# A change to a kernel

A Trainium2 kernel in raw Bass. Each change is traced through the code before it is run; then its result is given, and at the end why.

## The inputs

From the reference program:

~~~python
D_MODEL = 1024
BATCH = 1
SEQ = 256
DEPTH = 1
DEC_BATCH = 1
DEC_SEQ = 1024
PAST_LEN = 512
GRID_W = 64
D_CONV = 512
CONV_WIDTH = 31
N_HEADS_NA = 8
HEAD_DIM = 64
D_ATTN = N_HEADS_NA * HEAD_DIM
NA_ROWS_MAX = 8
NA_COLS = 16
N_EXPERTS = 16
D_EXPERT = 2048
EC_CAPACITY = 2
N_MOD = 6
EPS = 1e-6
D_IN = 2 * D_CONV + 3 * D_ATTN + 2 * D_MODEL
kernel_name = "hybrid_conformer_natten_ec_diffusion_step"
_drawn_inputs = setup_inputs
def setup_inputs(seed: int = 0) -> dict:
    key = jax.random.key(seed)
    ks = jax.random.split(key, 24)
    def nrm(k, shape, scale):
        return jax.random.normal(k, shape, jnp.float32) * scale
    L = DEPTH
    return {
        'x_prompt': nrm(ks[0], (BATCH, SEQ, D_MODEL), 1.0),
        'x_sample': nrm(ks[1], (DEC_BATCH, DEC_SEQ, D_MODEL), 1.0),
        'cache_ctx_k': nrm(ks[2], (DEC_BATCH, L, PAST_LEN, N_HEADS_NA, HEAD_DIM), 1.0),
        'cache_ctx_v': nrm(ks[3], (DEC_BATCH, L, PAST_LEN, N_HEADS_NA, HEAD_DIM), 1.0),
        'c': nrm(ks[4], (DEC_BATCH, D_MODEL), 1.0),
        'c_ctx': nrm(ks[5], (D_MODEL,), 1.0),
        'w_ada': nrm(ks[6], (L, D_MODEL, N_MOD * D_MODEL), 0.5 * D_MODEL ** -0.5),
        'b_ada': nrm(ks[7], (L, N_MOD * D_MODEL), 0.02),
        'norm1_g': 1.0 + nrm(ks[8], (L, D_MODEL), 0.02),
        'w_in': nrm(ks[9], (L, D_MODEL, D_IN), D_MODEL ** -0.5),
        'conv_dw_w': nrm(ks[10], (L, CONV_WIDTH, D_CONV), CONV_WIDTH ** -0.5),
        'conv_dw_b': nrm(ks[11], (L, D_CONV), 0.02),
        'conv_ln_g': 1.0 + nrm(ks[12], (L, D_CONV), 0.02),
        'conv_ln_b': nrm(ks[13], (L, D_CONV), 0.02),
        'w_conv_pw': nrm(ks[14], (L, D_CONV, D_MODEL), D_CONV ** -0.5),
        'na_rpb': nrm(ks[15], (L, N_HEADS_NA, 2 * NA_ROWS_MAX - 1, 2 * NA_COLS - 1), 0.1),
        'w_attn_o': nrm(ks[16], (L, D_ATTN, D_MODEL), D_ATTN ** -0.5),
        'w_out': nrm(ks[17], (L, D_MODEL, D_MODEL), D_MODEL ** -0.5),
        'norm2_g': 1.0 + nrm(ks[18], (L, D_MODEL), 0.02),
        'w_router': nrm(ks[19], (L, D_MODEL, N_EXPERTS), D_MODEL ** -0.5),
        'w_gate_e': nrm(ks[20], (L, N_EXPERTS, D_MODEL, D_EXPERT), D_MODEL ** -0.5),
        'w_up_e': nrm(ks[21], (L, N_EXPERTS, D_MODEL, D_EXPERT), D_MODEL ** -0.5),
        'w_down_e': nrm(ks[22], (L, N_EXPERTS, D_EXPERT, D_MODEL), D_EXPERT ** -0.5),
        'final_g': 1.0 + nrm(ks[23], (D_MODEL,), 0.02),
    }
def setup_inputs(seed=0):
    import zlib
    import numpy as np
    out = dict(_drawn_inputs(seed))
    spreads = {}
    factors = {'cache_ctx_k': 6.553,
     'cache_ctx_v': 5.582,
     'norm1_g': 3.104,
     'conv_dw_b': 8.0,
     'conv_ln_g': 8.0,
     'conv_ln_b': 8.0,
     'na_rpb': 174.183,
     'norm2_g': 7.209,
     'final_g': 23.729}
    for name, (base, spread) in spreads.items():
        noise = np.random.default_rng([zlib.crc32(name.encode()), seed]).standard_normal(out[name].shape)
        drawn = base * np.exp(spread * noise) if base else spread * noise
        out[name] = __import__('jax').numpy.asarray(drawn.astype(out[name].dtype))
    for name, factor in factors.items():
        out[name] = (out[name] * factor).astype(out[name].dtype)
    return out
~~~

## The kernel

This version passes the check below. Parts that the changes do not touch are left out, as marked.

~~~python
from contextlib import ExitStack
import numpy as np
import concourse.bass as bass
from concourse import mybir
ALU = mybir.AluOpType
ACT = mybir.ActivationFunctionType
F32 = mybir.dt.float32
U32 = mybir.dt.uint32
AX_X = mybir.AxisListType.X
ds = bass.ds
P = 128
D = 1024
KD = D // P
TS, TP = 1024, 256
T = TS + TP
NT = T // P
GRID_W = 64
ROWS = TS // GRID_W
PAST = 512
DC = 512
KC = DC // P
TAPS = 31
PAD = TAPS // 2
DH = 64
HEADS = 8
NE = 16
DE = 2048
KE = DE // P
CAP_S, CAP_P = 2 * TS // NE, 2 * TP // NE
CAP = CAP_S + CAP_P
EPS = 1e-6
MASKED = -1e30
RPB_R, RPB_C = 15, 31
SLOTS = 14
TOK = [(0, 512), (512, 512), (1024, 256)]
GLU_W = TS + TP + 4 * PAD
GLU_AT = [PAD, PAD + 512, TS + 3 * PAD]
CONV_W = GLU_W - 2 * PAD
CONV_AT = [0, 512, TS + 2 * PAD]
PAIRS = []
# ... lines 41 to 44 left out
def window_masks():
    q = np.arange(P) % GRID_W
    start = np.clip(q - 8, 0, GRID_W - 16)[:, None]
    kc = np.arange(GRID_W)[None, :]
    col = np.where((kc >= start) & (kc < start + 16), 0.0, MASKED).astype(np.float32)
    m = np.repeat(col[:, None, :], 10, axis=1)
    m[GRID_W:, 1, :] = MASKED
    m[:GRID_W, 9, :] = MASKED
    return np.ascontiguousarray(m)
def backbone(nc, A, O):
    ctx = ExitStack()
    with ctx:
        def sem(name):
            return ctx.enter_context(nc.semaphore(name))
        arena = ctx.enter_context(nc.sbuf_tensor("arena", [P, 53120], F32))
        def at(off, *dims):
            n = int(np.prod(dims))
            v = arena[:, off:off + n]
            if len(dims) == 1:
                return v
            names = "abcd"[:len(dims)]
            return v.rearrange(f"p ({' '.join(names)}) -> p {' '.join(names)}",
                               **{k: d for k, d in zip(names, dims)})
        bank = [ctx.enter_context(nc.psum_tensor(f"bank{i}", [P, 512], F32)) for i in range(8)]
        HT, CONV, GLU = 0, 10240, 15480
        Q, K, V = 21400, 26520, 31640
        R = 36760
        hT = at(HT, KD, T)
        conv = at(CONV, KC, CONV_W)
        glu = at(GLU, KC, GLU_W)
        qT = at(Q, KC, T)
# ... lines 76 to 86 left out
        S = at(R + 4096, 2, 576)
        Pr = at(R + 5248, 2, 1088)
        PT = at(R + 7424, 2, 1152)
        qz = at(R + 9728, 4, P)
        kraw = at(R + 4096, PAST // P, DC)
        kst = at(R + 6144, 2, DC)
        merged = at(K, KD, T)
        wm = [at(R + 3072 * i, 24, P) for i in range(2)]
        gs = at(R + 6144, 2, 2, 512)
        mt = at(R + 8192, 2, 2, 512)
        wo = at(HT, KD, D)
        x1 = at(R, NT, D)
        g1row = at(20480, 2, D)
        mt6 = at(22528, 2, 512)
        h2T = at(K, KD, T)
        slot = [at(4096 * i, 16, 256) for i in range(6)]
# ... lines 103 to 112 left out
        C = R + 10240
        def const(*dims):
            nonlocal C
            v = at(C, *dims)
            C += int(np.prod(dims))
            return v
# ... lines 119 to 128 left out
        marks = const(16)
# ... lines 130 to 136 left out
        GP = 2 * 32 + NE
        vals, valsR, idxu = const(P), const(P), const(P)
        idxf, idxfR = const(P), const(P)
        half_off = const(1)
        rows, dwr = at(C, P), at(C + P, DC)
        modrow = at(C + P + DC, 2, 256)
        braw = at(C, 2, SLOTS, GRID_W)
        mask = at(C + 2 * SLOTS * GRID_W, 10, GRID_W)
        diag = at(C, 2, P)
        affT = const(T)
        work = at(C, TS // 2)
        aff80 = at(C + TS // 2, 4, GP)
        affT_scr = affT[:, 0:D]
        lgT = affT[0:NE, :]
        C += T
        assert C <= 53120, C
        CV = dict(c=0, ctx=8, n1=16, n2=24, bada=32, dwb=80, lng=84, lnb=88)
        sh1, sc1, g1c, sh2, sc2, g2c = (mod[:, 8 * i:8 * i + 8, :] for i in range(6))
        xhat = nc.dram_tensor("xhat", (T, D), F32, kind="Internal").ap()
        yacc = nc.dram_tensor("yacc", (T, D), F32, kind="Internal").ap()
        RP = 64
        NR = HEADS * RPB_R * RPB_C
        rpbp = nc.dram_tensor("rpbp", (RP + NR + RP,), F32, kind="Internal")
# ... lines 160 to 172 left out
        wm_in = [sem(f"wm_in{i}") for i in range(2)]
# ... lines 174 to 189 left out
        ln_sum, ln_mid, ln_sq, ln_var, ln_std, ln_norm, ln_done = (
            sem(n) for n in ("ln_sum", "ln_mid", "ln_sq", "ln_var", "ln_std", "ln_norm", "ln_done"))
        bias_ok, qz_ok = sem("bias_ok"), sem("qz_ok")
        s_ready, s_added, nmax_ok, p_ok = sem("s_ready"), sem("s_added"), sem("nmax_ok"), sem("p_ok")
        tg_ready, tg_act, tg_dve, o_ready, o_done = sem("tg_ready"), sem("tg_act"), sem("tg_dve"), sem("o_ready"), sem("o_done")
        m_ready, m_sig, m_done = sem("m_ready"), sem("m_sig"), sem("m_done")
        g1_diag, g1_ps, g1_ok = sem("g1_diag"), sem("g1_ps"), sem("g1_ok")
        o6_ready, o6_done, x1_ok, sq6, std6, xs6 = (sem(n) for n in ("o6_ready", "o6_done", "x1_ok", "sq6", "std6", "xs6"))
        x_in6 = sem("x_in6")
        t6_ready, t6_act, t6_dve = sem("t6_ready"), sem("t6_act"), sem("t6_dve")
        lg_ready, ex_in, ex_ok, aff_ok, aT_ready, aT_ok, topk_ok, kt_ready, kt_ok = (
            sem(n) for n in ("lg_ready", "ex_in", "ex_ok", "aff_ok", "aT_ready", "aT_ok", "topk_ok", "kt_ready", "kt_ok"))
        xhat_out, state_out, y_out = sem("xhat_out"), sem("state_out"), sem("y_out")
# ... lines 203 to 210 left out
        m_free, vv_ready, e_loc, s_part, sum_ok, rinv_ok = (sem(n) for n in ("m_free", "vv_ready", "e_loc", "s_part", "sum_ok", "rinv_ok"))
        rinv6, router, q_ok = sem("rinv6"), sem("router"), sem("q_ok")
        UNITS = []
# ... lines 214 to 217 left out
        NU = len(UNITS)
        LOCAL_UNITS = 2 * len(PAIRS)
        def blocks(u):
            qt, tok, nr, _, _ = UNITS[u]
            if nr == 0:
                return [[(b * P, P, ("v", tok // P + b)) for b in range(TP // P)]]
            g = [[(b * P, P, ("v", tok // P + b)) for b in range(4)],
                 [(576 + b * P, P, ("c", b)) for b in range(4)]]
            if nr == 9:
                g.append([(512, GRID_W, ("v", tok // P + 4))])
            return g
        GROUPS = []
        def order():
            out = [("S", 0)]
            for u in range(NU):
                if u + 1 < NU:
                    out.append(("S", u + 1))
                if u >= 1:
                    out.append(("V", u - 1))
                out.append(("T", u))
                if u >= 3 and u % 2:
                    out.append(("O", (u - 3) // 2))
            out += [("V", NU - 1), ("O", NU // 2 - 1)]
            return out
        ORDER = order()
# ... lines 243 to 247 left out
        NG = len(GROUPS)
        assert NG % 3 == 0, NG
        BY_DVE = [k == "P" and g == 0 for k, _, g in GROUPS]
        NG_DVE, NG_ACT = sum(BY_DVE), NG - sum(BY_DVE)
        def group_done_at(eng, hh, par, i):
            n = sum(x == BY_DVE[i] for x in BY_DVE[:i + 1])
            if BY_DVE[i]:
                eng.wait_ge(tg_dve, hh * (2 * NG_DVE) + (par * NG_DVE + n))
            else:
                eng.wait_ge(tg_act, hh * (2 * NG_ACT) + (par * NG_ACT + n))
        def groups_before(eng, hh, par):
            eng.wait_ge(tg_dve, hh * (2 * NG_DVE) + par * NG_DVE)
            eng.wait_ge(tg_act, hh * (2 * NG_ACT) + par * NG_ACT)
        block = ctx.enter_context(nc.Block())
        def tile_groups():
            return [(c, tc) for tc in range(3) for c in range(KD)]
        @block.sync
        def _(sp):
            def vec(name, row):
                n = int(np.prod(A[name].shape)) // P
                flat = A[name]
                while len(flat.shape) > 1:
                    flat = flat[0]
                sp.dma_start(rows[row:row + n, :], flat.rearrange("(k p) -> k p", p=P)).then_inc(rows_in, 16)
# ... lines 272 to 275 left out
            def ws_load(s, src, n0, n1):
                sp.dma_start(ws[s][:, :, 0:P], src[:, :, ds(n0, P)]).then_inc(ws_in[s], 16)
                sp.dma_start(ws[s][:, :, P:2 * P], src[:, :, ds(n1, P)]).then_inc(ws_in[s], 16)
# ... lines 279 to 308 left out
            def load_bias(hp):
                for h in range(2):
                    for half in range(2):
                        off = RP + (1 - half) * RPB_C + 15 - (GRID_W - 1)
                        src = bass.AP(rpbp, off + (2 * hp + h) * RPB_R * RPB_C,
                                      [[1, GRID_W], [RPB_C, SLOTS], [1, GRID_W]])
                        sp.dma_start(braw[64 * half:64 * half + 64, h, :, :], src).then_inc(bias_in, 16)
            sp.wait_ge(rpb_done, 48)
            sp.wait_ge(ada_copied, 26)
# ... lines 318 to 328 left out
            sp.wait_ge(o_done, 4 * NU // 2)
            sp.wait_ge(tg_act, 4 * NG_ACT)
            sp.wait_ge(tg_dve, 4 * NG_DVE)
            sp.wait_ge(state_out, 32)
            def wm_load(s, n0):
                for k0, nk, src in ((0, 8, w_in[:, :, ds(n0 + 2560, P)]), (8, 8, w_in[:, :, ds(n0 + 3584, P)]),
                                    (16, 4, w_pw[:, :, ds(n0, P)]), (20, 4, w_ao[:, :, ds(n0, P)])):
                    sp.dma_start(wm[s][:, k0:k0 + nk, :], src).then_inc(wm_in[s], 16)
            sp.wait_ge(vv_ready, 4 * NU)
            wm_load(0, 0)
            wm_load(1, P)
            with sp.Fori(0, 3) as i:
                for s in range(2):
                    sp.wait_ge(m_ready, i * 6 + 3 * (s + 1))
                    wm_load(s, i * 256 + (256 + P * s))
            sp.wait_ge(m_ready, 24)
            sp.dma_start(wo, w_out).then_inc(wo_in, 16)
            sp.wait_ge(m_done, 24)
            sp.dma_start(x1[:, 0:8, :], A["x_sample"][0].rearrange("(t p) d -> p t d", p=P)).then_inc(x_in6, 16)
            sp.dma_start(x1[:, 8:10, :], A["x_prompt"][0].rearrange("(t p) d -> p t d", p=P)).then_inc(x_in6, 16)
            def expert_load(e, c):
                s = (c + 2) % 6
                if c < 8:
                    sp.dma_start(slot[s][:, 0:8, :], w_g[e, :, :, 256 * c:256 * c + 256]).then_inc(slot_in[s], 16)
                    sp.dma_start(slot[s][:, 8:16, :], w_u[e, :, :, 256 * c:256 * c + 256]).then_inc(slot_in[s], 16)
                else:
                    n = 256 * (c - 8)
                    sp.dma_start(slot[s][:, 8:16, :], w_d[e, :, 8:16, n:n + 256]).then_inc(slot_in[s], 16)
                    sp.dma_start(slot[s][:, 0:8, :], w_d[e, :, 0:8, n:n + 256]).then_inc(slot_in[s], 16)
            for c in range(3):
                expert_load(0, c)
            def x1_store(t):
                sp.wait_ge(x1_ok, 2 * t + 2)
                sp.dma_start(yacc[P * t:P * t + P, :], x1[:, t, :]).then_inc(x1_out[t // 4], 16)
            def xhat_store(t):
                sp.wait_ge(xs6, t + 1)
                sp.dma_start(xhat[P * t:P * t + P, :], x1[:, t, :]).then_inc(xhat_out, 16)
# ... lines 366 to 378 left out
            def second_half(e):
                for c in range(6, 12):
                    sp.wait_ge(gu_ready, e * 16 + 2 * (c - 5))
                    expert_load(e, c)
# ... lines 383 to 443 left out
            def gather(e):
                pool.wait_ge(gidx_ok, e + 1)
                if not isinstance(e, int):
                    pool.wait_ge(tin_ready, e * 16)
                pool.sem_inc(pool_turn, 1)
                for i, cap in enumerate((CAP_S, CAP_P)):
                    nc.gpsimd.indirect_dma_start(
                        out=xg[0:cap, i, :], out_offset=None, in_=xhat,
                        in_offset=bass.IndirectOffsetOnAxis(ap=gidx[0:cap, i:i + 1].bitcast(U32), axis=0)).then_inc(gathered, 16)
# ... lines 453 to 466 left out
        def _(pe):
            def mm(out, lhsT, rhs, start, stop):
                return nc.tensor.matmul(out, lhsT, rhs, start=start, stop=stop)
            def tr(out, in_, n):
                return nc.tensor.transpose(out, in_, ident[0:n, 0:n])
# ... lines 472 to 479 left out
            def ada(s, b):
                for k in range(KD):
                    last = mm(bank[b][0:2, 0:256], cs[:, k, :], ws[s][:, k, :], k == 0, k == KD - 1)
                last.then_inc(ada_ready, 1)
            def ada_turn(b, n):
                pe.wait_ge(ada_row, n)
                for half in range(2):
                    last = mm(bank[b][:, 256 + 2 * half:258 + 2 * half], modrow[0:2, b - 6, P * half:P * half + P],
                              ident[0:2, 0:2], True, True)
                last.then_inc(ada_cols, 1)
            def turn(src, tc, scaled, ready, act_done, dve_done, b0):
                t0, n = TOK[tc]
                for g, (c, _) in list(enumerate(tile_groups()))[KD * tc:KD * tc + KD]:
                    if c == 0:
                        pe.wait_ge(scaled, (t0 + n) // P)
                    if g >= 4:
                        pe.wait_ge(dve_done if g % 2 else act_done, (g - 4) // 2 + 1)
                    for t in range(n // P):
                        last = tr(bank[b0 + g % 4][:, P * t:P * t + P], src[:, t0 // P + t, P * c:P * c + P], P)
                    last.then_inc(ready, 1)
# ... lines 500 to 569 left out
            SL, SC, TB, OB = (0, 1), (2, 3), (4, 5, 6), 7
            def head_pair(t, tile_of, hp):
                return t[:, ds(hp, 1), tile_of].rearrange("p a n -> p (a n)")
            with pe.Fori(0, 2) as hh:
                for par in range(2):
# ... lines 575 to 578 left out
                    for kind, u in ORDER:
                        qt, tok, nr, _, hd = UNITS[min(u, NU - 1)]
                        if kind == "S":
# ... lines 582 to 584 left out
                            if nr:
                                if u >= 1:
                                    pe.wait_ge(s_added, sl_ + u)
                                w = nr * GRID_W // 2
                                for b in range(2):
# ... lines 590 to 623 left out
                            group_done_at(pe, hh, par, gcount - 3)
                            tr(bank[TB[gcount % 3]][:, 0:P], otok[:, u % 2, :], P).then_inc(tg_ready, 1)
                            gcount += 1
                groups_before(pe, hh, 2)
            pe.wait_ge(tg_act, 4 * NG_ACT)
            pe.wait_ge(tg_dve, 4 * NG_DVE)
            with pe.Fori(0, 4) as i:
                for s in range(2):
                    pe.wait_ge(wm_in[s], i * 64 + 64)
                    for tc, (t0, n) in enumerate(TOK):
                        b = 4 * ((3 * s + tc) % 2)
                        pe.wait_ge(m_free, i * 6 + (3 * s + tc + 1))
                        for which, k0, nk, src, c0 in ((0, 0, 8, hT, t0), (1, 8, 8, hT, t0), (2, 16, 4, conv, CONV_AT[tc]), (3, 20, 4, qT, t0)):
                            for k in range(nk):
                                last = mm(bank[b + which][:, 0:n], wm[s][:, k0 + k, :], src[:, k, c0:c0 + n], k == 0, k == nk - 1)
                        last.then_inc(m_ready, 1)
            for cnd in range(2):
                for c in range(KD):
                    n = cnd * KD + c
                    pe.wait_ge(g1_diag, n + 1)
                    if c == 0:
                        pe.wait_ge(m_done, 24)
                    last = mm(bank[4 + 2 * cnd + c // 4][:, P * (c % 4):P * (c % 4) + P], ones, diag[:, n % 2, :], True, True)
                    last.then_inc(g1_ps, 1)
            pe.wait_ge(wo_in, 16)
            def out_tile(t):
                for h in range(2):
                    n = 2 * t + h
                    if n >= 4:
                        pe.wait_ge(o6_done, n - 3)
                    for k in range(KD):
                        last = mm(bank[n % 4][:, :], merged[:, k, P * t:P * t + P], wo[:, k, 512 * h:512 * h + 512], k == 0, k == KD - 1)
                    last.then_inc(o6_ready, 1)
            def router_logits(tc):
                t0, n = TOK[tc]
                pe.wait_ge(t6_act, 4 * (tc + 1))
                pe.wait_ge(t6_dve, 4 * (tc + 1))
                pe.wait_ge(o6_done, 17 + tc)
                for k in range(KD):
                    last = mm(bank[tc][0:NE, 0:n], wr[:, k, :], h2T[:, k, t0:t0 + n], k == 0, k == KD - 1)
                last.then_inc(lgT_ready, 1)
# ... lines 665 to 688 left out
            last.then_inc(kt_ready, 1)
            def gathered_in(e, before):
                pe.wait_ge(gathered, 32 * e + 32)
                if before is not None:
                    pe.wait_ge(hid_ok, before * 16 + 16)
                for c in range(KD):
                    tr(bank[4 + c // 4][:, P * (c % 4):P * (c % 4) + P], xg[:, 0, P * c:P * c + P], P).then_inc(tin_ready, 1)
                for c in range(KD):
                    tr(bank[6][:, CAP_P * c:CAP_P * c + CAP_P], xg[0:CAP_P, 1, P * c:P * c + P], CAP_P).then_inc(tin_ready, 1)
# ... lines 698 to 734 left out
        def _(act):
            A_ = nc.scalar.activation
# ... lines 737 to 739 left out
            def ada_row_copy(b, n):
                act.wait_ge(ada_ready, n)
                A_(modrow[0:2, b - 6, :], bank[b][0:2, 0:256], ACT.Copy).then_inc(ada_row, 1)
            def ada_copy(b, n, tile0):
                act.wait_ge(ada_cols, n)
                A_(modraw[:, ds(tile0, 2), :], bank[b][:, 256:260].rearrange("p (a c) -> p a c", c=2), ACT.Copy).then_inc(ada_copied, 1)
# ... lines 746 to 760 left out
            def ada_steps(tc, n, tile0):
                if tc:
                    ada_copy(5 + tc, n + tc, tile0 + 2 * (tc - 1))
                if tc < 2:
                    ada_row_copy(6 + tc, n + (tc + 1))
            def leave(dst, tc_, Ac, Bc, ready, done):
                for g, (c, tc) in enumerate(tile_groups()):
                    if g % 2 == 0 and tc == tc_:
                        t0, n = TOK[tc]
                        cnd = 1 if tc == 2 else 0
                        act.wait_ge(ready, g + 1)
                        A_(dst[:, c, t0:t0 + n], bank[4 + g % 4][:, 0:n], ACT.Identity, bias=Bc[:, c, cnd:cnd + 1],
                           scale=Ac[:, c, cnd:cnd + 1]).then_inc(done, 1)
# ... lines 774 to 801 left out
            def squares(tc):
                t0, n = TOK[tc]
                c0 = CONV_AT[tc]
                act.wait_ge(ln_mid, 4 * (tc + 1))
                A_(sq[tc % 2][:, :, 0:n], conv[:, :, c0:c0 + n], ACT.Square).then_inc(ln_sq, 1)
            def deviation(tc):
                t0, n = TOK[tc]
                act.wait_ge(ln_var, tc + 1)
                A_(rs[:, t0:t0 + n], bank[2 * tc + 1][:, 0:n], ACT.Sqrt, bias=eps, scale=1.0 / DC).then_inc(ln_std, 1)
            def cached_keys(h):
                act.wait_ge(kc_ready, h + 1)
                A_(kcT[:, h, :], bank[6 + h % 2][:, :], ACT.Copy).then_inc(kc_done, 1)
            squares(0)
            for t in range(2):
                act.wait_ge(ks_ready, t + 1)
                A_(kst[:, t, :], bank[6 + t][:, :], ACT.Copy).then_inc(ks_done, 1)
            squares(1)
            cached_keys(0)
# ... lines 820 to 834 left out
            SC, TB = (2, 3), (4, 5, 6)
# ... lines 836 to 843 left out
            with act.Fori(0, 2) as hh:
                for par in range(2):
                    hp = hh * 2 + par
                    su = hh * (2 * NU) + par * NU
                    for kind, n in plan:
                        if kind == "E":
# ... lines 850 to 857 left out
                            if nr:
                                act.wait_ge(s_added, hh * (2 * LOCAL_UNITS) + (par * LOCAL_UNITS + u + 1))
                                A_(Pr[:, u % 2, 0:nr * GRID_W], S[:, u % 2, 0:nr * GRID_W], ACT.Exp, bias=nmx[:, u % 2:u % 2 + 1],
                                   accum_out=sums[:, u % 4, 0:1]).then_inc(e_loc, 1)
# ... lines 862 to 866 left out
                        elif not BY_DVE[n]:
# ... lines 868 to 870 left out
                            if what == "O":
                                A_(qT[:, ds(hp, 1), P * m:P * m + P].rearrange("p a n -> p (a n)"), src[:, 0:P], ACT.Copy).then_inc(tg_act, 1)
                            else:
                                if m >= 2:
                                    act.wait_ge(vv_ready, su + (m - 1))
                                blk = blocks(m)[g]
                                A_(PT[0:blk[0][1], m % 2, 512 * g:512 * g + P * len(blk)], src[0:blk[0][1], 0:P * len(blk)], ACT.Copy).then_inc(tg_act, 1)
            with act.Fori(0, 4) as i:
                for s in range(2):
                    for tc, (t0, n) in enumerate(TOK):
                        m = 3 * s + tc
                        act.wait_ge(m_ready, i * 6 + (m + 1))
                        act.wait_ge(m_free, i * 6 + (m + 1))
                        for g in range(2):
                            last = A_(gs[:, m % 2, g, 0:n], bank[4 * (m % 2) + g][:, 0:n], ACT.Sigmoid)
                            last.then_inc(m_sig, 1)
            for cnd in range(2):
                for h in range(2):
                    act.wait_ge(g1_ps, 8 * cnd + 4 * h + 4)
                    A_(g1row[:, cnd, 512 * h:512 * h + 512], bank[4 + 2 * cnd + h][:, :], ACT.Copy).then_inc(g1_ok, 1)
            def norms(tc):
                t0, t1 = TOK[tc][0] // P, sum(TOK[tc]) // P
                for t in range(t0, t1):
                    act.wait_ge(x1_ok, 2 * t + 2)
                    if t:
                        act.wait_ge(sq6, t)
                    A_(affT_scr, x1[:, t, :], ACT.Square, accum_out=ss[:, t:t + 1]).then_inc(sq6, 1)
                act.wait_ge(sq6, t1)
                A_(std[:, t0:t1], ss[:, t0:t1], ACT.Sqrt, bias=eps, scale=1.0 / D).then_inc(std6, 1)
            def logits_copy(tc):
                t0, n = TOK[tc]
                act.wait_ge(lgT_ready, tc + 1)
                A_(lgT[:, t0:t0 + n], bank[tc][0:NE, 0:n], ACT.Copy).then_inc(lgT_ok, 1)
            norms(0)
            norms(1)
# ... lines 906 to 914 left out
            act.wait_ge(aT_ready, 1)
            A_(affT[0:GP, 0:TS // 2], bank[0][0:GP, :], ACT.Copy).then_inc(aT_ok, 1)
            def xe_leave(e):
                for c in range(KD):
                    act.wait_ge(tin_ready, e * 16 + (8 if c >= 0 else 0))
                    A_(xeT[:, c, 0:CAP_S], bank[4 + c // 4][:, P * (c % 4):P * (c % 4) + P], ACT.Identity,
                       bias=sh2[:, c, 0:1], scale=A2[:, c, 0:1]).then_inc(xe_act, 1)
            xe_leave(0)
            with act.Fori(0, NE) as e:
# ... lines 924 to 929 left out
                for d in range(KD):
                    act.wait_ge(y_ready, e * 8 + (d + 1))
                    A_(yT[:, d, 0:CAP_S], bank[2 + d % 2][:, 0:CAP_S], ACT.Copy, scale=g2c[:, d, 0:1])
                    A_(yT[:, d, CAP_S:CAP], bank[2 + d % 2][:, CAP_S:CAP], ACT.Copy, scale=g2c[:, d, 1:2]).then_inc(yT_ok, 1)
            for t in range(NT):
                act.wait_ge(yf_in[t], 16)
# ... lines 936 to 942 left out
        def _(dve):
            V_ = nc.vector
            steps = [0]
            def link(ins):
                steps[0] += 1
                ins.then_inc(chain, 1)
                dve.wait_ge(chain, steps[0])
            V_.memset(marks[:, 0:1], 0.0).then_inc(ada_copied, 2)
            V_.memset(marks[:, 1:2], 0.0).then_inc(u_free, 3)
            V_.memset(marks[:, 2:3], 0.0).then_inc(m_free, 2)
            V_.memset(marks[:, 8:9], 0.0).then_inc(qk_free, 3)
            dve.wait_ge(pre, 1)
            V_.tensor_copy(colv, bank[4][:, 0:92]).then_inc(colv_ok, 1)
            dve.wait_ge(pre, 2)
            V_.tensor_copy(dw, bank[5][:, 0:P].rearrange("p (k t) -> p k t", t=32)[:, :, 0:TAPS]).then_inc(dw_ok, 1)
            dve.wait_ge(colv_ok, 1)
            for t in range(NT):
# ... lines 960 to 963 left out
                V_.tensor_tensor_reduce(arena[:, R + 8192:R + 8192 + D], xin[:, t, :], xin[:, t, :], 1.0, 0.0,
                                        ALU.mult, ALU.add, ss[:, t:t + 1]).then_inc(sq1, 1)
            def bcast(col, n):
                return colv[:, col:col + n].unsqueeze(2).to_broadcast((P, n, 2))
            dve.wait_ge(std1, 1)
            link(V_.reciprocal(rstd, std))
            def scale_rows(tc):
                t0, n = TOK[tc]
                for t in range(t0 // P, (t0 + n) // P):
                    V_.tensor_scalar(xin[:, t, :], xin[:, t, :], rstd[:, t:t + 1], None, ALU.mult).then_inc(xs1, 1)
            scale_rows(0)
            for tc, (t0, n) in enumerate(TOK):
                if tc < 2:
                    scale_rows(tc + 1)
                for c in range(1, KD, 2):
                    g = KD * tc + c
                    dve.wait_ge(t1_ready, g + 1)
                    V_.tensor_copy(hT[:, c, t0:t0 + n], bank[g % 4][:, 0:n]).then_inc(t1_dve, 1)
            dve.wait_ge(ada_copied, 10)
            link(V_.tensor_tensor(mod[:, 0:16, :], modraw[:, 0:16, :], bcast(CV["bada"], 16), ALU.add))
            link(V_.scalar_tensor_tensor(out=A1, in0=sc1, scalar=1.0, in1=bcast(CV["n1"], KD), op0=ALU.add, op1=ALU.mult))
            V_.memset(marks[:, 3:4], 0.0).then_inc(mod1_ok, 1)
            dve.wait_ge(t1_dve, 12)
            for tc, (t0, n) in enumerate(TOK):
                cnd = 1 if tc == 2 else 0
                for c in range(1, KD, 2):
                    V_.tensor_scalar(hT[:, c, t0:t0 + n], hT[:, c, t0:t0 + n], A1[:, c, cnd:cnd + 1], sh1[:, c, cnd:cnd + 1],
                                     ALU.mult, ALU.add).then_inc(h_dve, 1)
            def leave(dst, tc_, Ac, Bc, ready, done):
                for g, (c, tc) in enumerate(tile_groups()):
                    if g % 2 and tc == tc_:
                        t0, n = TOK[tc]
                        cnd = 1 if tc == 2 else 0
                        dve.wait_ge(ready, g + 1)
                        V_.tensor_scalar(dst[:, c, t0:t0 + n], bank[4 + g % 4][:, 0:n], Ac[:, c, cnd:cnd + 1], Bc[:, c, cnd:cnd + 1],
                                         ALU.mult, ALU.add).then_inc(done, 1)
            dve.wait_ge(pads, 1)
            with dve.Fori(0, 2) as i:
                for jj in range(2):
                    for tc, (t0, n) in enumerate(TOK):
                        m = 3 * jj + tc
                        dve.wait_ge(sg_ok, i * 6 + (m + 1))
                        V_.tensor_tensor(glu[:, ds(i * 2 + jj, 1), GLU_AT[tc]:GLU_AT[tc] + n].rearrange("p a n -> p (a n)"),
                                         bank[2 * tc][:, 0:n], sg[:, m % 2, 0:n], ALU.mult).then_inc(u_free, 1)
            dve.wait_ge(u_free, 15)
            base = steps[0]
            with dve.Fori(0, KC) as k:
                def row(t, off, w):
                    return t[:, ds(k, 1), off:off + w].rearrange("p a n -> p (a n)")
                V_.tensor_scalar(row(conv, 0, CONV_W), row(glu, 0, CONV_W), row(dw, 0, 1),
                                 colv[:, ds(k + CV["dwb"], 1)], ALU.mult, ALU.add).then_inc(chain, 1)
                for t in range(1, TAPS):
                    dve.wait_ge(chain, k * TAPS + (base + t))
# ... lines 1017 to 1039 left out
            SL, SC, TB, OB = (0, 1), (2, 3), (4, 5, 6), 7
# ... lines 1041 to 1048 left out
            NL = 3
            base = steps[0]
            with dve.Fori(0, 2) as hh:
                for par in range(2):
# ... lines 1053 to 1056 left out
                    for kind, n in plan:
                        if kind == "M":
# ... lines 1059 to 1064 left out
                            if nr:
                                w = nr * GRID_W // 2
                                V_.tensor_reduce(mx[:, u % 2, 2:3], sc_bank[:, 0:PAST], AX_X, ALU.max).then_inc(s_part, 1)
                                for b in range(2):
                                    bt = bias[par][hd][0][:, sl - 1:sl - 1 + nr, :] if nr == 8 else bias[par][hd][1]
                                    bt = bt.rearrange("p a n -> p (a n)")[:, b * w:b * w + w]
                                    V_.tensor_tensor_reduce(S[:, u % 2, b * w:b * w + w], bank[SL[b]][:, 0:w], bt, 1.0, MASKED,
                                                            ALU.add, ALU.max, mx[:, u % 2, b:b + 1]).then_inc(s_added if b else s_part, 1)
                                dve.wait_ge(s_added, hh * (2 * LOCAL_UNITS) + (par * LOCAL_UNITS + u + 1))
                                V_.tensor_reduce(nmx[:, u % 2:u % 2 + 1], mx[:, u % 2, 0:3], AX_X, ALU.max, negate=True).then_inc(nmax_ok, 1)
                            else:
                                V_.tensor_reduce(nmx[:, u % 2:u % 2 + 1], sc_bank[:, 0:TP], AX_X, ALU.max, negate=True).then_inc(nmax_ok, 1)
                        if kind == "G":
# ... lines 1078 to 1084 left out
                            if UNITS[m][2]:
                                V_.tensor_tensor(rsum[:, m % 4:m % 4 + 1], sums[:, m % 4, 0:1], sums[:, m % 4, 1:2], ALU.add).then_inc(sum_ok, 1)
                            else:
                                V_.tensor_copy(rsum[:, m % 4:m % 4 + 1], sums[:, m % 4, 1:2]).then_inc(sum_ok, 1)
# ... lines 1089 to 1095 left out
                                dve.wait_ge(tg_ready, hh * (2 * NG) + (par * NG + GROUPS.index(("O", m - 2, 0)) + 1))
                            for hd in range(2):
                                u = n - 1 + hd
                                last = V_.tensor_scalar(otok[:, m % 2, DH * hd:DH * hd + DH], bank[OB][:, DH * hd:DH * hd + DH],
                                                        rinv[:, u % 4:u % 4 + 1], None, ALU.mult)
                            last.then_inc(o_done, 1)
            with dve.Fori(0, 4) as i:
                for s in range(2):
                    for tc, (t0, n) in enumerate(TOK):
                        m = 3 * s + tc
                        dve.wait_ge(m_sig, i * 12 + 2 * (m + 1))
                        for g in range(2):
                            last = V_.tensor_tensor(mt[:, m % 2, g, 0:n], bank[4 * (m % 2) + 2 + g][:, 0:n], gs[:, m % 2, g, 0:n],
                                                    ALU.mult)
                        last.then_inc(m_free, 1)
                        dve.wait_ge(m_free, i * 6 + (m + 3))
                        V_.tensor_tensor(merged[:, ds(i * 2 + s, 1), t0:t0 + n].rearrange("p a n -> p (a n)"),
                                         mt[:, m % 2, 0, 0:n], mt[:, m % 2, 1, 0:n], ALU.add).then_inc(m_done, 1)
            dve.wait_ge(mod2_ok, 1)
            for cnd in range(2):
                for c in range(KD):
                    n = cnd * KD + c
                    if n >= 2:
                        dve.wait_ge(g1_ps, n - 1)
                    V_.tensor_scalar(diag[:, n % 2, :], ident, g1c[:, c, cnd:cnd + 1], None, ALU.mult).then_inc(g1_diag, 1)
            dve.wait_ge(g1_ok, 4)
            dve.wait_ge(x_in6, 32)
            def residual(t):
                cnd = 0 if t < TS // P else 1
                for h in range(2):
                    n = 2 * t + h
                    dve.wait_ge(o6_ready, n + 1)
                    cols = slice(512 * h, 512 * h + 512)
                    V_.tensor_tensor(mt6[:, n % 2, :], bank[n % 4][:, :], g1row[:, cnd, cols], ALU.mult).then_inc(o6_done, 1)
                    dve.wait_ge(o6_done, n + 1)
                    V_.tensor_tensor(x1[:, t, cols], x1[:, t, cols], mt6[:, n % 2, :], ALU.add).then_inc(x1_ok, 1)
            def normalise(tc):
                t0, t1 = TOK[tc][0] // P, sum(TOK[tc]) // P
                dve.wait_ge(std6, tc + 1)
                V_.reciprocal(rstd[:, t0:t1], std[:, t0:t1]).then_inc(rinv6, 1)
                dve.wait_ge(rinv6, tc + 1)
                dve.wait_ge(x1_out[tc], 16 * (t1 - t0))
                for t in range(t0, t1):
                    V_.tensor_scalar(x1[:, t, :], x1[:, t, :], rstd[:, t:t + 1], None, ALU.mult).then_inc(xs6, 1)
            for t in range(5):
                residual(t)
# ... lines 1142 to 1152 left out
            def rlink(ins):
                rt[0] += 1
                ins.then_inc(router, 1)
                dve.wait_ge(router, rt[0])
# ... lines 1157 to 1163 left out
            rlink(V_.tensor_reduce(small[:, 0, 0:NT], lgp, AX_X, ALU.max))
            V_.tensor_tensor(lg, lgp, small[:, 0, 0:NT].unsqueeze(2).to_broadcast((P, NT, NE)), ALU.subtract).then_inc(ex_in, 1)
            dve.wait_ge(ex_ok, 1)
            rlink(V_.tensor_reduce(small[:, 1, 0:NT], aff, AX_X, ALU.add))
# ... lines 1168 to 1204 left out
            def column(dst, e, done):
                V_.tensor_copy(dst[:, 0:1], iTu[:, 0, ds(e, 1)])
                V_.tensor_copy(dst[0:CAP_P, 1:2], iTu[0:CAP_P, 1, ds(e, 1)]).then_inc(done, 1)
            def xe_leave(e):
                dve.wait_ge(tin_ready, e * 16 + 16)
                for c in range(KD):
                    V_.tensor_scalar(xeT[:, c, CAP_S:CAP], bank[6][:, CAP_P * c:CAP_P * c + CAP_P], A2[:, c, 1:2], sh2[:, c, 1:2],
                                     ALU.mult, ALU.add).then_inc(xe_dve, 1)
# ... lines 1213 to 1236 left out
_OUTS = {"y_prompt": (1, TP, D), "y_sample": (1, TS, D), "state_k": (1, 1, TP, HEADS, DH), "state_v": (1, 1, TP, HEADS, DH)}
def kernel(**inputs):
# ... lines 1239 to 1243 left out
    for name, a in dict(inputs, window_masks=window_masks()).items():
        a = np.ascontiguousarray(a)
        arrays[f"in_{name}"] = a
        ins[name] = nc.dram_tensor(f"in_{name}", a.shape, mybir.dt.from_np(a.dtype), kind="ExternalInput").ap()
    for name, shape in _OUTS.items():
        outs[name] = nc.dram_tensor(f"out_{name}", shape, F32, kind="ExternalOutput").ap()
# ... lines 1250 to 1253 left out
~~~

## The check

Each version is built for the chip and then run in the instruction-level simulator with its race detector on. The run must end, and the outputs must be finite and agree with the reference within bounds. A version can fail by a data race, a semaphore race, a deadlock, NaN or inf, wrong values, a read of memory that it has not written, or a refusal by the build. The simulator fills memory that was never written with NaN and refuses most reads of bytes that still belong to an earlier tile.

## Change 1, to the kernel above

~~~diff
--- before.py
+++ after.py
@@ -5,6 +5,7 @@
 ALU = mybir.AluOpType
 ACT = mybir.ActivationFunctionType
 F32 = mybir.dt.float32
+F32R = mybir.dt.float32r
 U32 = mybir.dt.uint32
 AX_X = mybir.AxisListType.X
 ds = bass.ds
@@ -56,6 +57,7 @@
     with ctx:
         def sem(name):
             return ctx.enter_context(nc.semaphore(name))
+        arena_at = -(-nc.sbuf_base // 32) * 32
         arena = ctx.enter_context(nc.sbuf_tensor("arena", [P, 53120], F32))
         def at(off, *dims):
             n = int(np.prod(dims))
@@ -65,6 +67,9 @@
             names = "abcd"[:len(dims)]
             return v.rearrange(f"p ({' '.join(names)}) -> p {' '.join(names)}",
                                **{k: d for k, d in zip(names, dims)})
+        def rounded_at(name, off, *dims, dtype=F32R):
+            v = nc.alloc_sbuf_tensor_at(name, [P, int(np.prod(dims))], dtype, offset=arena_at + 4 * off)
+            return v[:, :].rearrange("p (a b) -> p a b", a=dims[0])
         bank = [ctx.enter_context(nc.psum_tensor(f"bank{i}", [P, 512], F32)) for i in range(8)]
         HT, CONV, GLU = 0, 10240, 15480
         Q, K, V = 21400, 26520, 31640
@@ -92,8 +97,11 @@
         kst = at(R + 6144, 2, DC)
         merged = at(K, KD, T)
         wm = [at(R + 3072 * i, 24, P) for i in range(2)]
-        gs = at(R + 6144, 2, 2, 512)
-        mt = at(R + 8192, 2, 2, 512)
+        w_up = [rounded_at(f"w_up{i}", R + 6144 + 2048 * i, 16, P) for i in range(2)]
+        w_down = [rounded_at(f"w_down{i}", R + 3072 * i, 16, P) for i in range(2)]
+        h_up = rounded_at("h_up", GLU, KD, 512)
+        h_down = rounded_at("h_down", HT, KD, T)
+        h_whole = rounded_at("h_whole", HT, KD, T, dtype=F32)
         wo = at(HT, KD, D)
         x1 = at(R, NT, D)
         g1row = at(20480, 2, D)
@@ -142,7 +150,8 @@
         modrow = at(C + P + DC, 2, 256)
         braw = at(C, 2, SLOTS, GRID_W)
         mask = at(C + 2 * SLOTS * GRID_W, 10, GRID_W)
-        diag = at(C, 2, P)
+        gs = [at(GLU + 4096, 2, 512), at(C, 2, 512)]
+        diag = at(C + D, 2, P)
         affT = const(T)
         work = at(C, TS // 2)
         aff80 = at(C + TS // 2, 4, GP)
@@ -193,6 +202,7 @@
         s_ready, s_added, nmax_ok, p_ok = sem("s_ready"), sem("s_added"), sem("nmax_ok"), sem("p_ok")
         tg_ready, tg_act, tg_dve, o_ready, o_done = sem("tg_ready"), sem("tg_act"), sem("tg_dve"), sem("o_ready"), sem("o_done")
         m_ready, m_sig, m_done = sem("m_ready"), sem("m_sig"), sem("m_done")
+        wh_ok, wl_ok, hh_ok, hl_ok = sem("wh_ok"), sem("wl_ok"), sem("hh_ok"), sem("hl_ok")
         g1_diag, g1_ps, g1_ok = sem("g1_diag"), sem("g1_ps"), sem("g1_ok")
         o6_ready, o6_done, x1_ok, sq6, std6, xs6 = (sem(n) for n in ("o6_ready", "o6_done", "x1_ok", "sq6", "std6", "xs6"))
         x_in6 = sem("x_in6")
@@ -337,13 +347,18 @@
             sp.wait_ge(vv_ready, 4 * NU)
             wm_load(0, 0)
             wm_load(1, P)
-            with sp.Fori(0, 3) as i:
-                for s in range(2):
-                    sp.wait_ge(m_ready, i * 6 + 3 * (s + 1))
-                    wm_load(s, i * 256 + (256 + P * s))
+            for tc in range(3):
+                with sp.Fori(0, 3) as i:
+                    for s in range(2):
+                        sp.wait_ge(m_ready, i * 2 + (8 * tc + s + 1))
+                        wm_load(s, i * 256 + (256 + P * s))
+                if tc < 2:
+                    for s in range(2):
+                        sp.wait_ge(m_ready, 8 * tc + 7 + s)
+                        wm_load(s, P * s)
             sp.wait_ge(m_ready, 24)
             sp.dma_start(wo, w_out).then_inc(wo_in, 16)
-            sp.wait_ge(m_done, 24)
+            sp.wait_ge(m_done, 26)
             sp.dma_start(x1[:, 0:8, :], A["x_sample"][0].rearrange("(t p) d -> p t d", p=P)).then_inc(x_in6, 16)
             sp.dma_start(x1[:, 8:10, :], A["x_prompt"][0].rearrange("(t p) d -> p t d", p=P)).then_inc(x_in6, 16)
             def expert_load(e, c):
@@ -627,22 +642,31 @@
                 groups_before(pe, hh, 2)
             pe.wait_ge(tg_act, 4 * NG_ACT)
             pe.wait_ge(tg_dve, 4 * NG_DVE)
-            with pe.Fori(0, 4) as i:
-                for s in range(2):
-                    pe.wait_ge(wm_in[s], i * 64 + 64)
-                    for tc, (t0, n) in enumerate(TOK):
-                        b = 4 * ((3 * s + tc) % 2)
-                        pe.wait_ge(m_free, i * 6 + (3 * s + tc + 1))
-                        for which, k0, nk, src, c0 in ((0, 0, 8, hT, t0), (1, 8, 8, hT, t0), (2, 16, 4, conv, CONV_AT[tc]), (3, 20, 4, qT, t0)):
-                            for k in range(nk):
-                                last = mm(bank[b + which][:, 0:n], wm[s][:, k0 + k, :], src[:, k, c0:c0 + n], k == 0, k == nk - 1)
+            for tc, (t0, n) in enumerate(TOK):
+                with pe.Fori(0, 4) as i:
+                    for s in range(2):
+                        pe.wait_ge(wm_in[s], i * 64 + (256 * tc + 64))
+                        pe.wait_ge(m_free, i * 2 + (8 * tc + s + 1))
+                        for which, k0, src, c0 in ((2, 16, conv, CONV_AT[tc]), (3, 20, qT, t0)):
+                            for k in range(KC):
+                                mm(bank[4 * s + which][:, 0:n], wm[s][:, k0 + k, :], src[:, k, c0:c0 + n], k == 0, k == KC - 1)
+                        pe.wait_ge(wl_ok, i * 2 + (8 * tc + s + 1))
+                        pe.wait_ge(hl_ok, 2 * (tc + 1))
+                        for which in range(2):
+                            out = bank[4 * s + which][:, 0:n]
+                            for k in range(KD):
+                                w_hi, w_lo = w_up[s][:, 8 * which + k, :], w_down[s][:, 8 * which + k, :]
+                                h_hi, h_lo = h_up[:, k, 0:n], h_down[:, k, t0:t0 + n]
+                                mm(out, w_hi, h_hi, k == 0, False)
+                                mm(out, w_hi, h_lo, False, False)
+                                last = mm(out, w_lo, h_hi, False, k == KD - 1)
                         last.then_inc(m_ready, 1)
             for cnd in range(2):
                 for c in range(KD):
                     n = cnd * KD + c
                     pe.wait_ge(g1_diag, n + 1)
                     if c == 0:
-                        pe.wait_ge(m_done, 24)
+                        pe.wait_ge(m_done, 26)
                     last = mm(bank[4 + 2 * cnd + c // 4][:, P * (c % 4):P * (c % 4) + P], ones, diag[:, n % 2, :], True, True)
                     last.then_inc(g1_ps, 1)
             pe.wait_ge(wo_in, 16)
@@ -875,15 +899,36 @@
                                     act.wait_ge(vv_ready, su + (m - 1))
                                 blk = blocks(m)[g]
                                 A_(PT[0:blk[0][1], m % 2, 512 * g:512 * g + P * len(blk)], src[0:blk[0][1], 0:P * len(blk)], ACT.Copy).then_inc(tg_act, 1)
-            with act.Fori(0, 4) as i:
-                for s in range(2):
-                    for tc, (t0, n) in enumerate(TOK):
-                        m = 3 * s + tc
-                        act.wait_ge(m_ready, i * 6 + (m + 1))
-                        act.wait_ge(m_free, i * 6 + (m + 1))
-                        for g in range(2):
-                            last = A_(gs[:, m % 2, g, 0:n], bank[4 * (m % 2) + g][:, 0:n], ACT.Sigmoid)
-                            last.then_inc(m_sig, 1)
+            def weight_hi(s, loads):
+                act.wait_ge(wm_in[s], loads)
+                A_(w_up[s], wm[s][:, 0:16, :], ACT.Copy).then_inc(wh_ok, 1)
+            def sigmoids(s, n, before):
+                act.wait_ge(m_ready, before + 1)
+                act.wait_ge(m_done, before + 1)
+                for g in range(2):
+                    A_(gs[s][:, g, 0:n], bank[4 * s + g][:, 0:n], ACT.Sigmoid).then_inc(m_sig, 1)
+            act.wait_ge(s_added, 4 * LOCAL_UNITS)
+            act.wait_ge(tg_act, 4 * NG_ACT)
+            def h_hi(tc):
+                t0, n = TOK[tc]
+                for q in range(2):
+                    A_(h_up[:, 4 * q:4 * q + 4, 0:n], hT[:, 4 * q:4 * q + 4, t0:t0 + n], ACT.Copy).then_inc(hh_ok, 1)
+            h_hi(0)
+            weight_hi(0, 64)
+            weight_hi(1, 64)
+            for tc, (t0, n) in enumerate(TOK):
+                with act.Fori(0, 3) as i:
+                    for s in range(2):
+                        sigmoids(s, n, i * 2 + (8 * tc + s))
+                        weight_hi(s, i * 64 + (256 * tc + 128))
+                sigmoids(0, n, 8 * tc + 6)
+                if tc < 2:
+                    weight_hi(0, 256 * tc + 320)
+                    act.wait_ge(m_ready, 8 * tc + 8)
+                    h_hi(tc + 1)
+                sigmoids(1, n, 8 * tc + 7)
+                if tc < 2:
+                    weight_hi(1, 256 * tc + 320)
             for cnd in range(2):
                 for h in range(2):
                     act.wait_ge(g1_ps, 8 * cnd + 4 * h + 4)
@@ -950,6 +995,7 @@
             V_.memset(marks[:, 0:1], 0.0).then_inc(ada_copied, 2)
             V_.memset(marks[:, 1:2], 0.0).then_inc(u_free, 3)
             V_.memset(marks[:, 2:3], 0.0).then_inc(m_free, 2)
+            V_.memset(marks[:, 9:10], 0.0).then_inc(m_done, 2)
             V_.memset(marks[:, 8:9], 0.0).then_inc(qk_free, 3)
             dve.wait_ge(pre, 1)
             V_.tensor_copy(colv, bank[4][:, 0:92]).then_inc(colv_ok, 1)
@@ -1099,18 +1145,38 @@
                                 last = V_.tensor_scalar(otok[:, m % 2, DH * hd:DH * hd + DH], bank[OB][:, DH * hd:DH * hd + DH],
                                                         rinv[:, u % 4:u % 4 + 1], None, ALU.mult)
                             last.then_inc(o_done, 1)
-            with dve.Fori(0, 4) as i:
-                for s in range(2):
-                    for tc, (t0, n) in enumerate(TOK):
-                        m = 3 * s + tc
-                        dve.wait_ge(m_sig, i * 12 + 2 * (m + 1))
-                        for g in range(2):
-                            last = V_.tensor_tensor(mt[:, m % 2, g, 0:n], bank[4 * (m % 2) + 2 + g][:, 0:n], gs[:, m % 2, g, 0:n],
-                                                    ALU.mult)
-                        last.then_inc(m_free, 1)
-                        dve.wait_ge(m_free, i * 6 + (m + 3))
-                        V_.tensor_tensor(merged[:, ds(i * 2 + s, 1), t0:t0 + n].rearrange("p a n -> p (a n)"),
-                                         mt[:, m % 2, 0, 0:n], mt[:, m % 2, 1, 0:n], ALU.add).then_inc(m_done, 1)
+            def weight_lo(s, tiles):
+                dve.wait_ge(wh_ok, tiles)
+                V_.tensor_tensor(w_down[s], wm[s][:, 0:16, :], w_up[s].bitcast(F32), ALU.subtract).then_inc(wl_ok, 1)
+            def gated(s, t0, n, c, before):
+                for g in range(2):
+                    dve.wait_ge(m_sig, before * 2 + (g + 1))
+                    last = V_.tensor_tensor(gs[s][:, g, 0:n], bank[4 * s + 2 + g][:, 0:n], gs[s][:, g, 0:n], ALU.mult)
+                last.then_inc(m_free, 1)
+                dve.wait_ge(m_free, before + 3)
+                V_.tensor_tensor(merged[:, ds(c, 1), t0:t0 + n].rearrange("p a n -> p (a n)"),
+                                 gs[s][:, 0, 0:n], gs[s][:, 1, 0:n], ALU.add).then_inc(m_done, 1)
+            def h_lo(tc):
+                t0, n = TOK[tc]
+                for q in range(2):
+                    dve.wait_ge(hh_ok, 2 * tc + q + 1)
+                    ks = slice(4 * q, 4 * q + 4)
+                    V_.tensor_tensor(h_down[:, ks, t0:t0 + n], h_whole[:, ks, t0:t0 + n], h_up[:, ks, 0:n].bitcast(F32), ALU.subtract).then_inc(hl_ok, 1)
+            h_lo(0)
+            weight_lo(0, 1)
+            weight_lo(1, 2)
+            for tc, (t0, n) in enumerate(TOK):
+                with dve.Fori(0, 3) as i:
+                    for s in range(2):
+                        gated(s, t0, n, i * 2 + s, i * 2 + (8 * tc + s))
+                        weight_lo(s, i * 2 + (8 * tc + s + 3))
+                gated(0, t0, n, 6, 8 * tc + 6)
+                if tc < 2:
+                    weight_lo(0, 8 * tc + 9)
+                    h_lo(tc + 1)
+                gated(1, t0, n, 7, 8 * tc + 7)
+                if tc < 2:
+                    weight_lo(1, 8 * tc + 10)
             dve.wait_ge(mod2_ok, 1)
             for cnd in range(2):
                 for c in range(KD):
~~~

### Trace

1. The diff, in order.
   - It adds `F32R`.
   - It adds `arena_at` and `rounded_at`, which place named tensors over the arena.
   - It replaces `gs`/`mt` at R+6144 and R+8192 with `w_up`, `w_down`, `h_up`, `h_down` and `h_whole`.
   - `gs` moves to GLU+4096 and C; `diag` moves to C+D.
   - It adds semaphores `wh_ok`, `wl_ok`, `hh_ok`, `hl_ok`.
   - SP reloads `wm` once per token chunk, and its `m_done` bound becomes 26.
   - PE loops chunk first, with banks 4s..4s+3, and splits the gate products into three F32R products.
   - ACT gains `weight_hi`, `h_hi` and `sigmoids`.
   - DVE gains a mark giving `m_done` 2, plus `weight_lo`, `gated` and `h_lo`.

2. Layout in floats.
   - `w_up` covers R+6144..R+10240, ending exactly where the constants start at C.
   - `w_down[s]` covers the first 2048 floats of `wm[s]`, exactly `wm[s][:, 0:16, :]`; the fp32 parts 16:24 are untouched.
   - `h_up` is 15480..19576 and `gs[0]` is 19576..20600, inside glu (15480..20840).
   - `h_down` is 0..10240, which is hT.
   - `gs[1]` is C..C+1024 and `diag` is C+1024..C+1280, which is exactly `affT`'s T=1280. The arena does not grow.

3. Does `gs[0]` collide with `g1row` at 20480? They share 20480..20600. ACT writes `g1row` after `g1_ps`, and PE issues the first such matmul only after `pe.wait_ge(m_done, 26)`. SP's expert loads into slots 2 to 4 (8192..20480) also follow `m_done` 26. Ordered.

4. `diag` is written by DVE before PE waits on anything, but it no longer shares bytes with `gs[1]`. The last reads of `gs[1]` are DVE's own. ACT's `norms` scratch over C..C+1024 comes after its `g1_ps` waits, which follow `m_done` 26.

5. First writes over attention storage. `h_up` may cover bytes read in attention; the placement lines are left out. ACT waits `s_added` for 4*LOCAL_UNITS, the last DVE bias read, and `tg_act` for 4*NG_ACT. The last group is the final "O", which PE transposes after every V product. `gs[1]` lies over `braw`, whose bias results the last `s_added` operation has already consumed. `w_up` lies over Pr, PT and qz. `weight_hi(0, 64)` waits `wm_in`, whose loads SP issues after `tg_act`, `tg_dve`, `o_done`, `state_out` and `vv_ready`. Closed as far as the printed lines reach.

6. Load counts. A load adds 64 per slot. Tile m = 8tc+2i+s.
   - tc=0, i=0: PE wants 64.
   - tc=1, i=2: 128+320=448, the seventh load; loads 1 to 4 belong to tc 0, then one between chunks, then i=0 and i=1, so the seventh is i=2.
   - tc=2, i=3: 768, the twelfth. SP makes 1+3+1+3+1+3=12.
   - SP waits: `i * 2 + (8 * tc + s + 1)` is completion of the tile that used the slot; between chunks `8 * tc + 7 + s` is tile 8tc+6+s.
   
   Each load's four DMAs finish before the next load of that slot starts, because PE must first pass the wait. The Trainium skill's DMA page warns of two DMAs in flight sharing a semaphore; here each wait takes the full sum of all four.

7. `weight_hi` in the loop waits `i * 64 + (256 * tc + 128)`, the load for tile m+2; the tail waits 256tc+320, the first load of the next chunk. `wh_ok` counts tiles 1, 2, then 3 and on. `weight_lo` waits 3 at i=0,s=0, 8tc+8 at i=2,s=1, then 8tc+9 and 8tc+10. PE's `wl_ok` wait is m+1. All agree.

8. Can `weight_hi` overwrite `w_up[s]` while it is read? The load it waits for followed `m_ready` of tile m, which followed PE's reads, which followed `wl_ok` and so DVE's read. No. SP's overwrite of `wm[s]` has the same chain, covering ACT's read and DVE's in-place write.

9. Gate counts. `m_free` starts at 2 and is m+3 after tile m. PE at tile m waits m+1, so tile m-2 has left the same four banks; its sigmoids were consumed through `m_sig` 2m-3 and 2m-2. DVE waits m_sig `before * 2 + (g + 1)`: tile 0 takes 1 and 2; tile 13 takes 27 and 28; tile 23 takes 47 and 48. Two increments per tile match.

10. `gs[s]` is now multiplied in place. Could ACT refill it before the add reads it? `act.wait_ge(m_done, before + 1)` with the initial 2 means tile m-2's add is complete. DVE's add waits `m_free >= before + 3`, its own second product; the first product is earlier on the same queue, and the PSUM page gives VectorE a strict FIFO. The final `m_done` is 2+24=26, matching both printed bounds. A wait on `m_done` in a left-out line cannot be judged.

11. Activation split. `h_hi(0)` gives `hh_ok` 2 and `h_lo(0)` gives `hl_ok` 2; PE wants 2(tc+1), namely 2, 4, 6. Before `h_hi(tc+1)` ACT waits `m_ready` 8tc+8, so all tiles of chunk tc have finished with `h_up`. Chunk tc+1's columns of `h_down` are not read by PE until `hl_ok`, and ACT's read of hT precedes DVE's in-place write through `hh_ok`. `wo` arrives after `m_ready` 24.

12. Deadlock at the chunk seam? Take tc=0. PE tile 7 needs `m_free` 8 (tile 5 gated), load 4 of slot 1 and `wl_ok` 8, all before the tails. ACT does sigmoid 6, waits load 5 of slot 0 (SP after `m_ready` 7), then `m_ready` 8, then `h_hi(1)`. DVE gates 6, does `weight_lo(0, 9)` and `h_lo(1)`, then gates 7. PE tile 8 needs `m_free` 9, which is tile 6 gated. ACT's sigmoid 7 needs `m_done` 8, tile 5. Every edge points backwards.

13. Data under new names. `h_whole` is fp32 and never written under its own name, but its bytes are hT's, complete long before. `w_up`, `w_down`, `h_up` and `h_down` are written as F32R by ACT or DVE before PE reads them, and every split product has both operands F32R. In-place operands coincide element for element. `arena_at` must equal the arena's start; its formula rounds `sbuf_base` to 32, read just before the arena is allocated. The Trainium skill does not say how that allocator aligns.

14. Accumulation: each bank 4s+0 and 4s+1 starts with `k == 0` on the first product and stops on the last. Banks 2 and 3 of the set hold separate groups. N is 512 or 256, within one bank. Values: hi·hi + hi·lo + lo·hi drops only lo·lo, which is tiny.

15. First use of banks: PE keeps its `tg_act` and `tg_dve` waits ahead of the loop, so the attention readers are finished.

16. Weighing: no fault is established. The riskiest new access is ACT's refill of `gs[s]` against DVE's add, closed by `act.wait_ge(m_done, before + 1)`. What remains is how the builder treats the overlaid F32R tensors. The forecast is a pass.

Verdict before the run: it passes the check (chance of passing: 77 in 100).

### Result

The version read memory that it had not written, or went out of bounds.

~~~text
RuntimeError: Attempt to read data for sbuf tensor h_whole_55 (id: 13) accessed memory that's potentially conflicting with
  - arena (line 61, 
~~~

## Trying a fix

The message, cut after "(line 61,", says that a read through `h_whole` touched memory that conflicts with `arena`; line 61 of the changed file allocates `arena`. `h_whole` is a separate tensor, placed by `rounded_at` over HT, and no instruction writes it. The activations in those bytes were written through `hT`, an `arena` view. `h_lo(0)` reads `h_whole` as its first input, so the read is refused although the bytes are complete and ordered. Step 13 saw the missing write but accepted it. The change's `h_whole` operand in `h_lo` set this off. The read must go through the name that wrote the bytes, as `weight_lo` does with `wm[s]`. Copying into `h_whole` would add work and storage. The printed `w_up`, `w_down`, `h_up` and `h_down` reads use their writers' names.

~~~diff
--- before.py
+++ after.py
@@ -102,5 +102,4 @@
         h_up = rounded_at("h_up", GLU, KD, 512)
         h_down = rounded_at("h_down", HT, KD, T)
-        h_whole = rounded_at("h_whole", HT, KD, T, dtype=F32)
         wo = at(HT, KD, D)
         x1 = at(R, NT, D)
@@ -1162,5 +1161,5 @@
                     dve.wait_ge(hh_ok, 2 * tc + q + 1)
                     ks = slice(4 * q, 4 * q + 4)
-                    V_.tensor_tensor(h_down[:, ks, t0:t0 + n], h_whole[:, ks, t0:t0 + n], h_up[:, ks, 0:n].bitcast(F32), ALU.subtract).then_inc(hl_ok, 1)
+                    V_.tensor_tensor(h_down[:, ks, t0:t0 + n], hT[:, ks, t0:t0 + n], h_up[:, ks, 0:n].bitcast(F32), ALU.subtract).then_inc(hl_ok, 1)
             h_lo(0)
             weight_lo(0, 1)
~~~

`hT` has the same shape, offset and element type as `h_whole`, but it is the name under which the bytes were written. Each chunk is read through `hT` before `h_down` replaces exactly that chunk, so later chunks still belong to `arena`. No semaphore count or storage total grows. The remaining risk is coarse tracking of the strided overlay, or a fault in the loops after this early stop. A pass is likely. Chance of passing: 80 in 100.

The patched version was refused by the build.

~~~text
DOES NOT COMPILE: (TensorTensor: I-8461)Source Kernel "kernel:"File "kernel.py",line 1163 [INTERNAL_ERROR] [NCC_IBIR228] State buffer allocation failed: total size of tensors that need to be allocated in state buffer to execute I-8461 exceeds state buffer per-partition capacity.
Total accessed bytes per partition: 269832
Tensor details:
arena: 212480 Bytes per Partition and total of: 27197440 Bytes in SB
h_up_53: 16384 Bytes per Partition and total of: 2097152 Bytes in SB
h_down_54: 40960 Bytes per Partition and total of: 5242880 Bytes in SB
SB partition size: 229376
[cut]
~~~

### A second try, on top of the first

The build stopped at the patched line before a run could test the read through `hT`. The first patch fell short: it put `arena` beside `h_up` and `h_down` in one `h_lo` instruction. The verifier charges each in full per partition: `arena` 212480, `h_up` 16384 and `h_down` 40960 bytes, 269824 together. It reports 269832 against 229376. Their overlap does not reduce the charge. The change's whole-activation `h_up` and `h_down` make the instruction too large once it names `arena`. Beside `arena` only 16896 bytes remain. A repair needs smaller named pieces. Two `h_up` halves of 8192 bytes and one `h_down` piece of 5120 per k give 225792. Using one F32 name for all of `hT` would overload its instructions with constants in `arena`. `weight_lo` takes 228864, so it fits.

~~~diff
--- before.py
+++ after.py
@@ -100,6 +100,6 @@
         w_up = [rounded_at(f"w_up{i}", R + 6144 + 2048 * i, 16, P) for i in range(2)]
         w_down = [rounded_at(f"w_down{i}", R + 3072 * i, 16, P) for i in range(2)]
-        h_up = rounded_at("h_up", GLU, KD, 512)
-        h_down = rounded_at("h_down", HT, KD, T)
+        h_up = [rounded_at(f"h_up{q}", GLU + 2048 * q, 4, 512) for q in range(2)]
+        h_down = [rounded_at(f"h_down{k}", HT + T * k, 1, T) for k in range(KD)]
         wo = at(HT, KD, D)
         x1 = at(R, NT, D)
@@ -656,5 +656,5 @@
                             for k in range(KD):
                                 w_hi, w_lo = w_up[s][:, 8 * which + k, :], w_down[s][:, 8 * which + k, :]
-                                h_hi, h_lo = h_up[:, k, 0:n], h_down[:, k, t0:t0 + n]
+                                h_hi, h_lo = h_up[k // 4][:, k % 4, 0:n], h_down[k][:, 0, t0:t0 + n]
                                 mm(out, w_hi, h_hi, k == 0, False)
                                 mm(out, w_hi, h_lo, False, False)
@@ -912,5 +912,5 @@
                 t0, n = TOK[tc]
                 for q in range(2):
-                    A_(h_up[:, 4 * q:4 * q + 4, 0:n], hT[:, 4 * q:4 * q + 4, t0:t0 + n], ACT.Copy).then_inc(hh_ok, 1)
+                    A_(h_up[q][:, :, 0:n], hT[:, 4 * q:4 * q + 4, t0:t0 + n], ACT.Copy).then_inc(hh_ok, 1)
             h_hi(0)
             weight_hi(0, 64)
@@ -1160,6 +1160,7 @@
                 for q in range(2):
                     dve.wait_ge(hh_ok, 2 * tc + q + 1)
-                    ks = slice(4 * q, 4 * q + 4)
-                    V_.tensor_tensor(h_down[:, ks, t0:t0 + n], hT[:, ks, t0:t0 + n], h_up[:, ks, 0:n].bitcast(F32), ALU.subtract).then_inc(hl_ok, 1)
+                    for k in range(4 * q, 4 * q + 4):
+                        last = V_.tensor_tensor(h_down[k][:, 0, t0:t0 + n], hT[:, k, t0:t0 + n], h_up[q][:, k % 4, 0:n].bitcast(F32), ALU.subtract)
+                    last.then_inc(hl_ok, 1)
             h_lo(0)
             weight_lo(0, 1)
~~~

Every `h_lo` instruction now charges 225792 bytes, and `h_hi` 220672, both below 229376 even with the message's extra 8. The pieces keep the old addresses, and `hl_ok` still rises twice per chunk, now on the last of four subtractions in one DVE queue, as `m_free` does after two products. The remaining risks are the `hT` reads beside overlaid pieces and faults after this point, since the loops have not been simulated. A pass is likely. Chance of passing: 77 in 100.

The patched version passed the check.

The runs confirm that reading through `hT` and splitting the overlays satisfy the check together; neither was shown to pass alone, and the patched version was not run on a chip. For a chip the first patch only quiets the check: the same bytes are read in the same order. The second lets the build accept that read: it writes the same differences to the same addresses, in eight narrow subtractions per chunk instead of two wide ones. "would add work and storage" is false of storage: `h_whole` overlays `HT`. "No semaphore count or storage total grows" missed the builder's per-instruction total. The second try's 225792 counts `arena`, one `h_up` half and one `h_down` piece, since each subtraction names only one half; two halves would give 233984, above the limit. Both tries also rest on left-out lines: the printed writes of `hT` cover only the odd `k`.

## Why change 1 failed

The rule, from the check's text and the first message, is that most reads under one tensor's name are refused while the bytes belong to another. Since only `h_lo` reads `h_whole`, its first call is the first such read.

The second rule comes from the build's message: an instruction is charged the full size of each tensor it names, however small its slices and whatever overlaps. The failing version's `h_lo` named three overlays, 98304 bytes in all, and left `arena` out. Restoring the written name brought `arena` in.

Before the change, the printed SBUF views were all views of `arena`, so writes and reads shared one name and one charge.

On the naming fault only the checker objects. `h_whole` has the address and dtype of `hT`, assuming `arena_at` is the arena's start, and `hh_ok` orders ACT's read before the in-place write. The failing version was not run on a chip.

The trace in hindsight. Step 13 met the fault and closed it: "`h_whole` is fp32 and never written under its own name, but its bytes are hT's, complete long before." It assumed that identical bytes satisfy the checker. Step 16 then left "how the builder treats the overlaid F32R tensors" open. The failing version's objection was the simulator's and concerned the F32 tensor. The builder's objection came only once `h_lo` named `arena` beside whole overlays.

Step 4 is wrong that DVE writes `diag` "before PE waits on anything": DVE reaches `diag` after its last `gated`, which needs PE's `m_ready` 24, so PE has passed all its loop waits by then. Its finding that `diag` and `gs[1]` share no bytes stands. The counts in steps 6 to 12 hold on a recount, and the patched version leaves those of `hh_ok` and `hl_ok` as they were.

To carry over. When a change lays a new named tensor over an existing allocation, check for each read, through the old name or the new one, that the last write of those bytes went through the same name; equal addresses and a correct semaphore order do not satisfy this simulator. Then add up, for each instruction, the full sizes of the tensors it names and compare the sum with the partition's size, since the builder counts overlaid ones separately.
